# A change to a kernel

A Trainium2 kernel in Tile for eight cores. Each change is traced through the code before it is run; then its result is given, and at the end why.

## The inputs

From the reference program:

~~~python
D_MODEL = 1024
BATCH = 1
SEQ = 512
DEPTH = 1
GLA_HEADS = 4
GLA_DK = D_MODEL // 8
GLA_DV = D_MODEL // 4
GLA_GATE_RANK = 16
GLA_TAU = 16.0
GLA_CHUNK = 64
GLA_K_WIDTH = GLA_HEADS * GLA_DK
GLA_V_WIDTH = GLA_HEADS * GLA_DV
ATT_GROUPS = ((128, 1), (512, 4), (2048, 16))
ATT_HEADS_PER_GROUP = 8
ATT_HEAD_DIM = 64
ATT_BLOCK = 128
ROT_DIM = ATT_HEAD_DIM // 4
ROPE_THETA = 500000.0
ATT_QKV_WIDTH = len(ATT_GROUPS) * ATT_HEADS_PER_GROUP * ATT_HEAD_DIM
ATT_OUT_WIDTH = ATT_HEADS_PER_GROUP * ATT_HEAD_DIM
IN_SPLIT_SIZES = (GLA_K_WIDTH, GLA_K_WIDTH, GLA_V_WIDTH, GLA_V_WIDTH, GLA_GATE_RANK,
                  ATT_QKV_WIDTH, ATT_QKV_WIDTH, ATT_QKV_WIDTH, D_MODEL, D_MODEL)
IN_WIDTH = sum(IN_SPLIT_SIZES)
N_EXPERTS = 32
TOP_K = 4
EXPERT_FF = D_MODEL
SWIGLU_LIMIT = 7.0
SWIGLU_ALPHA = 1.702
MOE_BLOCK = 128
EPS = 1e-5
kernel_name = 'hybrid_gla_dilated_attn_moe'
_drawn_inputs = setup_float32
def setup_float32(seed: int = 0) -> dict:
    key = jax.random.key(0)
    ks = jax.random.split(key, 17)
    def nrm(k, shape, scale):
        return jax.random.normal(k, shape, jnp.float32) * scale
    return {
        'x': nrm(ks[0], (BATCH, SEQ, D_MODEL), 1.0),
        'norm_mix_g': 1.0 + nrm(ks[1], (DEPTH, D_MODEL), 0.02),
        'w_in': nrm(ks[2], (DEPTH, D_MODEL, IN_WIDTH), D_MODEL ** -0.5),
        'gla_gate_up': nrm(ks[3], (DEPTH, GLA_GATE_RANK, GLA_K_WIDTH), GLA_GATE_RANK ** -0.5),
        'gla_gate_bias': nrm(ks[4], (DEPTH, GLA_K_WIDTH), 0.1),
        'gla_norm_g': 1.0 + nrm(ks[5], (DEPTH, GLA_DV), 0.02),
        'w_branch_gla': nrm(ks[6], (DEPTH, GLA_V_WIDTH, D_MODEL), GLA_V_WIDTH ** -0.5),
        'w_branch_att': nrm(ks[7], (DEPTH, ATT_OUT_WIDTH, D_MODEL), ATT_OUT_WIDTH ** -0.5),
        'w_mix_out': nrm(ks[8], (DEPTH, D_MODEL, D_MODEL), D_MODEL ** -0.5),
        'norm_ffn_g': 1.0 + nrm(ks[9], (DEPTH, D_MODEL), 0.02),
        'router_w': nrm(ks[10], (DEPTH, D_MODEL, N_EXPERTS), D_MODEL ** -0.5),
        'router_b': nrm(ks[11], (DEPTH, N_EXPERTS), 0.01),
        'expert_w_gate_up': nrm(ks[12], (DEPTH, N_EXPERTS, D_MODEL, 2 * EXPERT_FF), D_MODEL ** -0.5),
        'expert_b_gate_up': nrm(ks[13], (DEPTH, N_EXPERTS, 2 * EXPERT_FF), 0.01),
        'expert_w_down': nrm(ks[14], (DEPTH, N_EXPERTS, EXPERT_FF, D_MODEL), EXPERT_FF ** -0.5),
        'expert_b_down': nrm(ks[15], (DEPTH, N_EXPERTS, D_MODEL), 0.01),
        'norm_final_g': 1.0 + nrm(ks[16], (D_MODEL,), 0.02),
    }
def setup_float32(seed=0):
    import zlib
    import numpy as np
    out = dict(_drawn_inputs(seed))
    spreads = {}
    factors = {'expert_b_gate_up': 8.0, 'expert_b_down': 8.0, 'norm_final_g': 2.859}
    for name, (base, spread) in spreads.items():
        noise = np.random.default_rng([zlib.crc32(name.encode()), seed]).standard_normal(out[name].shape)
        drawn = base * np.exp(spread * noise) if base else spread * noise
        out[name] = jnp.asarray(drawn.astype(out[name].dtype))
    for name, factor in factors.items():
        out[name] = (out[name] * factor).astype(out[name].dtype)
    return out
def setup_inputs():
    return {k: jnp.asarray(v).astype(jnp.bfloat16) for k, v in setup_float32(0).items()}
~~~

## The kernel

This version passes the check below. Parts that the changes do not touch are left out, as marked.

~~~python
import numpy as np
import ml_dtypes
from concourse import mybir
import concourse.bass as bass
BF = mybir.dt.bfloat16
F32 = mybir.dt.float32
FH = mybir.dt.float16
A = mybir.AluOpType
AF = mybir.ActivationFunctionType
RG = [list(range(8))]
EPS = 1e-5
CAP = 96
ALLC = ("core_a", "core_b", "hbm")
def input_shard_spec():
    return {
        "gla_gate_up": (None, None, ("core_a", "core_b")),
        "gla_gate_bias": (None, ("core_a", "core_b")),
        "gla_norm_g": (None, "hbm"),
        "w_branch_gla": (None, None, ALLC),
        "w_branch_att": (None, None, ALLC),
        "w_mix_out": (None, ALLC, None),
        "expert_w_gate_up": (None, ALLC, None, None),
        "expert_b_gate_up": (None, ALLC, None),
        "expert_w_down": (None, ALLC, None, None),
    }
def _tables():
    bf = ml_dtypes.bfloat16
    ident = np.eye(128, dtype=np.float32)
    ii = np.arange(128)
    NEG = -1e30
    q, k = ii[:, None], ii[None, :]
    g0 = np.concatenate([np.where(k >= q, 0.0, NEG), np.where(k <= q, 0.0, NEG)], 1)
    def dil(d):
        off = np.where((q - k) % d == 0, 0.0, NEG)
        dg = np.where(((q - k) % d == 0) & (k <= q), 0.0, NEG)
        return np.concatenate([off, off, off, dg], 1)
    masks = np.concatenate([g0, dil(4), dil(16)], 1)
    j, i = ii[:, None], ii[None, :]
    glam = ((j // 64 == i // 64) & (j <= i)).astype(np.float32)
    ustrict = (j < i).astype(np.float32)
    rot = np.zeros((128, 128), np.float32)
    for h in range(2):
        for m in range(8):
            rot[h * 64 + m + 8, h * 64 + m] = 1
            rot[h * 64 + m, h * 64 + m + 8] = 1
    cb = np.concatenate([rot, glam, ustrict, masks], 1).astype(bf)
    ident = ident.astype(bf)
    inv = 500000.0 ** (-np.arange(8, dtype=np.float32) * (2.0 / 16))
    ang = (np.arange(512, dtype=np.float32)[:, None] * inv[None, :]).astype(np.float32)
    c, s = np.cos(ang).T, np.sin(ang).T
    C = np.ones((64, 512), np.float32)
    S = np.zeros((64, 512), np.float32)
# ... lines 53 to 56 left out
    ct = np.tile(C, (2, 1)).astype(np.float16)
    st = np.tile(S, (2, 1)).astype(np.float32)
    return ident, cb, ct, st
def kernel(tc, ins, outs):
# ... lines 61 to 64 left out
    cb_d = nc.inline_tensor(cb_np, name="cb_tab")
# ... lines 66 to 70 left out
    w_in = ins["w_in"]
    def dma(o, i):
        return nc.sync.dma_start(out=o, in_=i)
    def tt(o, a, b, op, eng=None):
        return (eng or nc.vector).tensor_tensor(out=o, in0=a, in1=b, op=op)
    def ts(o, i, s1, op0, s2=None, op1=None, eng=None):
        kw = {} if op1 is None else dict(op1=op1)
        return (eng or nc.vector).tensor_scalar(out=o, in0=i, scalar1=s1, scalar2=s2, op0=op0, **kw)
    def stt(o, a, s, b, op0, op1, **kw):
        return nc.vector.scalar_tensor_tensor(out=o, in0=a, scalar=s, in1=b, op0=op0, op1=op1, **kw)
    def act(o, i, f, **kw):
        return nc.scalar.activation(out=o, in_=i, func=f, **kw)
    def mm(o, l, r, st, sp, **kw):
        return nc.tensor.matmul(o, lhsT=l, rhs=r, start=st, stop=sp, **kw)
    def exch(out_, in_, **kw):
        with tc.collective(replica_groups=RG, shared_outs=[out_], sems=1) as cc:
            (s,) = cc.sems
            inc = cc.remote_dma_broadcast_einops(out_, in_, remote_sem=s, **kw)
            return cc.wait_inc(s, inc, acquire=[out_]).ins
    import contextlib
    es = contextlib.ExitStack()
    with es:
        cst = es.enter_context(tc.sbuf_pool(name="cst", bufs=1))
# ... lines 94 to 98 left out
        def ps(shape=(128, 512), dt=F32):
            return pool[0].tile(list(shape), dt, tag="ps", name="ps")
        def bank(tag, bufs, esz):
            n = 2048 if tag == "t2" else {"b8": 8192, "b4": 4096, "t1": 1024}[tag]
            def f(shape, dt, name):
                return cst.tile(shape, dt, tag=tag, bufs=bufs, name=name)
            return f
        b8 = bank("b8", 2, 0)
        b4 = bank("b4", 4, 0)
        t2 = bank("t2", 5, 0)
        t1 = bank("t1", 3, 0)
        ones = cst.tile([128, 128], BF, name="ones")
        nc.vector.memset(ones[:], 1.0)
        xT = pe.tile([128, 8, 512], FH, name="xT")
        rmask = pe.tile([128, 512], BF, name="rmask")
        nc.vector.memset(rmask[:], 1.0)
        nc.vector.memset(rmask[:].rearrange("p (c i) -> p c i", i=64)[:, :, 0:1], 0.0)
        def warm(rhs, n):
            p = ps()
            for i in range(n):
                mm(p[:, 0:rhs.shape[-1]], ones[:], rhs, True, True)
        ident = cst.tile([128, 128], BF, name="ident")
        dma(ident[:], id_d[:])
        x_sb = pe.tile([128, 4, 1024], BF, name="x_sb", offset=0)
        for b in range(4):
            dma(x_sb[:, b, :], ins["x"][0, b * 128:(b + 1) * 128, :])
        vr = pe.tile([26, 128], BF, name="vr")
# ... lines 126 to 131 left out
        c64 = pid * 64
        def wload(dst, off, n):
            dma(dst, w_in[0, :, bass.ds(off, n)].rearrange("(k p) n -> p k n", p=128))
        R1 = 16384
        wV = pe.tile([128, 8, 464], BF, name="wV", offset=R1)
        wA = [pe.tile([128, 8, 128], BF, name="wA%d" % i, offset=R1 + 7424 + 2048 * i) for i in range(8)]
# ... lines 138 to 147 left out
        cb = cst.tile([128, 128], BF, name="ustr")
        rg = pe.tile([128, 256], BF, name="rg")
        dma(rg[:], cb_d[:, 0:256])
        rot, glam = rg[:, 0:128], rg[:, 128:256]
        ct = pe.tile([128, 512], FH, name="ct", offset=R2 + 2048)
        dma(ct[:], ct_d[:])
        st = pe.tile([128, 512], F32, name="st", offset=R2)
# ... lines 155 to 157 left out
        gup = pe.tile([16, 128], BF, name="gup")
# ... lines 159 to 161 left out
        masks = pe.tile([128, 1280], BF, name="masks")
# ... lines 163 to 167 left out
        xo = pe.tile([64, 1024], BF, name="xo")
# ... lines 169 to 177 left out
        rw_b = cst.tile([128, 8, 32], BF, name="rw_b")
        dma(rw_b[:], ins["router_w"][0].rearrange("(k p) n -> p k n", p=128))
        rb_b = cst.tile([64, 32], BF, name="rb_b")
        dma(rb_b[:], ins["router_b"][0:1, :].broadcast_to([64, 32]))
        bdn = cst.tile([32, 1024], BF, name="bdn")
        dma(bdn[:], ins["expert_b_down"][0])
        br = pe.tile([32, 256], BF, name="br")
        dma(br[:], ins["expert_b_gate_up"][0].rearrange("e (t n) -> (e t) n", n=256))
        def wsrc(e, i):
            return ins["expert_w_gate_up"][0, e, :, i * 1024:(i + 1) * 1024] if i < 2 else ins["expert_w_down"][0, e]
        def wtile(pool_, e, i, gate=None):
            t = pool_.tile([128, 8, 1024], BF, tag="w", name="w")
            src = wsrc(e, i)
            for q in range(4):
                if gate is not None:
                    with tc.issue_after(gate):
                        nc.gpsimd.tensor_copy(t[0:1, 2 * q, 0:1], ident[0:1, 0:1])
                dma(t[:, 2 * q:2 * q + 2], src[q * 256:(q + 1) * 256].rearrange("(k p) n -> p k n", p=128))
            return t
        wt = {}
# ... lines 198 to 200 left out
        identh = cst.tile([128, 128], FH, name="identh")
        mh1 = cst.tile([128, 1], F32, name="mh1")
        nc.vector.memset(mh1[:], -0.5)
        epst = cst.tile([128, 1], F32, name="epst")
        nc.vector.memset(epst[:], EPS)
        nc.scalar.preload_act_table_set("natural_log_exp_and_others")
        ssq = cst.tile([128, 4], F32, name="ssq")
        rss, xss, pts = [], [None] * 4, [None] * 4
        def x_sq(b):
            junk = pe.tile([128, 1024], BF, name="junk%d" % b, offset=12288 + 2048 * (b % 2))
            if b == 0:
                stt(junk[:], x_sb[:, b, :], 1.0, x_sb[:, b, :], A.mult, A.mult, accum_out=ssq[:, b:b + 1])
            else:
                act(junk[:], x_sb[:, b, :], AF.Square, accum_out=ssq[:, b:b + 1])
        def x_ts(b):
            rs = cst.tile([128, 1], F32, name="rs", bufs=4)
            ts(rs[:], ssq[:, b:b + 1], 1.0 / 1024, A.mult, EPS, A.add)
            nc.gpsimd.tensor_tensor(out=rs[:], in0=rs[:], in1=mh1[:], op=A.pow)
            rss.append(rs)
        def x_xs(b):
            xs = pe.tile([128, 1024], FH, name="xs%d" % b, offset=8192 + 2048 * (b % 2))
            ts(xs[:], x_sb[:, b, :], rss[b][:, 0:1], A.mult)
            p = ps(shape=(128, 1024), dt=FH)
            for k in range(8):
                nc.tensor.transpose(p[:, k * 128:(k + 1) * 128], xs[:, k * 128:(k + 1) * 128], identh[:])
            pts[b] = p
        def x_ev(b):
            pv = pts[b][:].rearrange("p (k j) -> p k j", k=8)
            tt(xT[:, 0:5, b * 128:(b + 1) * 128], pv[:, 0:5, :], gmix[:, 0:5].unsqueeze(2).broadcast_to([128, 5, 128]), A.mult)
            for k in range(5, 8):
                act(xT[:, k, b * 128:(b + 1) * 128], pv[:, k, :], AF.Copy, scale=gmix[:, k:k + 1])
        ET = mybir.EngineType
        with tc.manual_schedule(engines={ET.PE, ET.DVE, ET.Activation}):
# ... lines 234 to 239 left out
            vec = cst.tile([128, 26], F32, name="vec")
# ... lines 241 to 258 left out
        def proj(t):
            p = ps()
            for k in range(8):
                mm(p[:], wA[t][:, k, :], xT[:, k, :], k == 0, k == 7)
            return p
        roped = [None] * 3
        lows = [None] * 3
        def rope_tile(t):
            p = proj(t)
            raw = pe.tile([128, 512], FH, name="raw%d" % t, offset=R2 + 3072 + 1024 * (t % 2))
# ... lines 269 to 271 left out
            o = pe.tile([128, 512], FH, name="ro%d" % t)
            ta = pe.tile([128, 512], FH, name="ta")
# ... lines 274 to 276 left out
            lo = pe.tile([64, 512], FH, name="lo%d" % t)
# ... lines 278 to 280 left out
        avt = pe.tile([128, 4, 192], FH, name="avt")
        gvt = pe.tile([128, 4, 256], FH, name="gvt")
        glt = pe.tile([128, 4, 16], FH, name="glt")
# ... lines 284 to 293 left out
        glrT = pe.tile([16, 512], FH, name="glrT", offset=12288)
# ... lines 295 to 297 left out
        s32 = lambda name, i: pe.tile([128, 512], F32, name=name, offset=2048 * i)
# ... lines 299 to 305 left out
        lnb = cst.tile([128, 1], F32, name="lnb")
        nc.vector.memset(lnb[:], float(np.log(128.0 ** -0.5)))
        dec = pe.tile([128, 8], F32, name="dec")
# ... lines 309 to 315 left out
        qe = pe.tile([128, 512], BF, name="qe")
        ke = pe.tile([128, 512], BF, name="ke")
        kd = pe.tile([128, 512], BF, name="kd")
        ysa = t1([64, 512], FH, "ysa")
        oh = []
        def gla_k():
            p = proj(4)
            tt(ke[:], p[:], e2[:], A.mult)
            tt(kd[:].rearrange("p (c i) -> p c i", i=64), ke[:].rearrange("p (c i) -> p c i", i=64),
               dec[:].unsqueeze(2).broadcast_to([128, 8, 64]), A.mult)
            p = proj(3)
            tt(qe[:], p[:], e1[:], A.mult)
        def gla_state():
# ... lines 329 to 331 left out
            kdt = pe.tile([128, 4, 128], BF, name="kdt")
# ... lines 333 to 337 left out
            at = pe.tile([128, 512], BF, name="at")
# ... lines 339 to 342 left out
            stb = pe.tile([128, 7, 256], BF, name="stb", offset=12288)
            for n in range(7):
# ... lines 345 to 349 left out
                stf = pe.tile([128, 256], F32, name="stf", bufs=2)
# ... lines 351 to 365 left out
        def sigm(o, z, tmp):
            ts(tmp, z, -80.0, A.max)
            act(tmp, tmp, AF.Exp, scale=-1.0)
            act(tmp, tmp, AF.Ln, bias=1.0)
            act(o, tmp, AF.Exp, scale=-1.0)
        s32b = lambda name: pe.tile([128, 512], F32, name=name, offset={"gz": R1 + 7424 + 6144, "gs": R1 + 7424 + 8192, "rsd": R2, "gt": R2 + 3072}[name])
        gs, gz = s32b("gs"), s32b("gz")
        def gla_gr():
            p = proj(5)
            ts(gz[:], p[:], gng, A.mult)
            sigm(gs[:], p[:], gs[:])
            tt(gz[:], gz[:], gs[:], A.mult)
        def gla_out():
            ssp = ps()
            for half in (1, 0):
                sq = pe.tile([128, 512], BF, name="sq%d" % half, offset=R1 + 5120 + 1024 * half)
# ... lines 382 to 387 left out
            ysg = pe.tile([128, 512], FH, name="ysg")
# ... lines 389 to 392 left out
        def att(qb):
# ... lines 394 to 397 left out
            mx = pe.tile([128, 8], F32, name="mx", bufs=2)
            pr = pe.tile([128, 1280], FH, name="pr%d" % qb, offset=R1 + 2560 * (qb % 2))
            done = []
            base = 0
            for pi, gs_ in enumerate(parts):
                sc = pool[0].tile([128, 1024], F32, tag="sc", bufs=2, name="sc")
# ... lines 404 to 430 left out
            prT = pe.tile([128, 10, 128], FH, name="prT%d" % qb, offset=R1 + 7424 + 2560 * (qb % 2))
# ... lines 432 to 446 left out
        def gates():
            for t in (6, 7):
                p = proj(t)
                z = cst.tile([128, 512], FH, name="sg%d" % t)
                zt = s32b("gt")
                sigm(z[:], p[:], zt[:])
                sgs.append(z)
# ... lines 454 to 470 left out
        for two in range(2):
            nc.tensor.transpose(p[:, two * 32:two * 32 + 32], br[:, bass.ds(two, 128, step=2)], ident[0:32, 0:32])
        bgu = cst.tile([128, 2, 4, 8], F32, name="bgu")
        nc.vector.tensor_copy(bgu[:].rearrange("p a b c -> p (a b c)"), p[:, 0:64])
        rw = cst.tile([128, 8, 32], F32, name="rw")
        tt(rw[:], rw_b[:], gffn.unsqueeze(2).broadcast_to([128, 8, 32]), A.mult, eng=nc.gpsimd)
        rbf = cst.tile([64, 32], F32, name="rbf")
        nc.gpsimd.tensor_copy(rbf[:], rb_b[:])
        pe_cm.__exit__(None, None, None)
        wp2 = es.enter_context(tc.sbuf_pool(name="wp2", bufs=5, reuse_waits="tile"))
        wt[order[3]] = wtile(wp2, *order[3])
        wt[order[4]] = wtile(wp2, *order[4], gate=m1)
# ... lines 483 to 491 left out
        mga = cst.tile([128, 512], F32, name="mga")
# ... lines 493 to 495 left out
        for hf in range(2):
# ... lines 497 to 510 left out
        wt[order[5]] = wtile(wp2, *order[5], gate=m2)
        hT = cst.tile([128, 512], F32, name="hT")
        hnTb = t1([128, 512], FH, "hnTb")
        sp_ = ps()
        lp = ps()
        for hf in range(2):
            s_ = slice(hf * 256, hf * 256 + 256)
            hp = ps()
            mm(hp[:, 0:256], ident[:], xoT[:, s_], True, False)
            for s in range(8):
                mm(hp[:, 0:256], identh[:], rcv2[hf][:, s, :], False, s == 7)
            nc.vector.tensor_copy(hT[:, s_], hp[:, 0:256])
            sq2 = cst.tile([128, 256], BF, name="sq2", bufs=2)
            act(sq2[:], hT[:, s_], AF.Square)
            nc.vector.tensor_copy(hnTb[:, s_], hT[:, s_])
            for k in range(4):
                mm(sp_[0:64, 0:1], sq2[:, k * 64:(k + 1) * 64], ones[:, 0:1], hf == 0 and k == 0, hf == 1 and k == 3)
            for k in range(4):
                kk = hf * 4 + k
                mm(lp[0:64, 0:32], hT[:, kk * 64:(kk + 1) * 64], rw[:, kk, :], kk == 0, kk == 7)
        def rstd_of(sp, nm_):
            r = cst.tile([64, 1], F32, name=nm_)
            ts(r[:], sp[0:64, 0:1], 1.0 / 1024, A.mult, EPS, A.add)
            nc.gpsimd.tensor_tensor(out=r[:], in0=r[:], in1=mh1[0:64, :], op=A.pow)
            return r
        r2 = rstd_of(sp_, "r2")
# ... lines 537 to 541 left out
        lg = cst.tile([64, 32], F32, name="lg")
        stt(lg[:], lp[0:64, 0:32], r2[:, 0:1], rbf[:], A.mult, A.add)
        mx8 = cst.tile([64, 8], F32, name="mx8")
        nc.vector.max(out=mx8[:], in_=lg[:])
        nm = cst.tile([64, 1], F32, name="nm")
        ts(nm[:], mx8[:, 0:1], -1.0, A.mult)
        gex = cst.tile([64, 32], F32, name="gex")
        act(gex[:], lg[:], AF.Exp, bias=nm[:, 0:1])
        gsum = cst.tile([64, 2], F32, name="gsum")
        nc.vector.memset(mx8[:, 4:8], 3.0e38)
        lg2 = cst.tile([64, 32], F32, name="lg2")
        nc.vector.match_replace(out=lg2[:], in_to_replace=mx8[:], in_values=lg[:], imm_value=-3.0e38)
        msk = cst.tile([64, 32], F32, name="msk")
# ... lines 555 to 557 left out
        gd = cst.tile([64, 32], F32, name="gd")
        ts(gd[:], gex[:], gsum[:, 1:2], A.mult)
        ga = cst.tile([128, 4, 4], F32, name="ga")
        exch(ga[:], gd[:], rearrange="R (j p) (S e) -> S (R p) j e", sizes=dict(j=4, p=16))
        warm(hnTb[:], 16)
        hn_all = cst.tile([128, 4, 1024], FH, name="hn_all")
        m3 = exch(hn_all[:], hnk[:], repeat="R (j p) f -> S (R p) j f", sizes=dict(j=4, p=16))
        for n_ in range(6, 8):
            wt[order[n_]] = wtile(wp2, *order[n_], gate=m3)
        gdb = cst.tile([64, 32], BF, name="gdb")
        nc.vector.tensor_copy(gdb[:], gd[:])
        p = ps(dt=BF)
        nc.tensor.transpose(p[0:32, 0:64], gdb[:], ident[0:64, 0:64])
        gdT = cst.tile([32, 64], BF, name="gdT")
        nc.vector.tensor_copy(gdT[:], p[0:32, 0:64])
        pqs = [pool[0].tile([128, 1024], F32, tag="sc", bufs=2, name="pq%d" % i) for i in range(2)]
        for t_ in pqs:
            nc.vector.memset(t_[:], 0.0)
        for n_ in range(8, 12):
            wt[order[n_]] = wtile(wp if n_ < 11 else wp2, *order[n_])
        mk = cst.tile([128, 16], BF, name="mk")
        gav = ga[:].rearrange("p j e -> p (j e)")
        ts(mk[:], gav, 0.0, A.is_gt)
        pp = ps()
        mm(pp[:, 0:16], ustr[:], mk[:], True, False, skip_group_check=True)
        for sh in (1, 2, 3):
            mm(pp[:, 4 * sh:16], ones[:], mk[:, 0:16 - 4 * sh], False, False, skip_group_check=True)
        pos = cst.tile([128, 16], F32, name="pos")
        ts(pos[:], mk[:], -10000.0, A.mult, 10000.0, A.add)
        tt(pos[:], pos[:], pp[:, 0:16], A.add)
        for j in range(4):
            mm(pp[:, 16:20], ones[:], mk[:, 4 * j:4 * j + 4], False, j == 3, skip_group_check=True)
        cnt = cst.tile([1, 4], mybir.dt.int32, name="cnt")
        ts(cnt[:], pp[0:1, 16:20], 1.0, A.max, float(CAP), A.min)
        thr = cst.tile([1, 4, 5], F32, name="thr")
        for i in range(5):
            ts(thr[:, :, i], pp[0:1, 16:20], float(CAP * (i + 1)), A.is_gt)
        npf = cst.tile([1, 5], F32, name="npf")
        nc.vector.tensor_reduce(out=npf[:, 0:4], in_=thr[:], op=A.add, axis=mybir.AxisListType.X)
        nc.vector.tensor_reduce(out=npf[:, 4:5], in_=npf[:, 0:4], op=A.add, axis=mybir.AxisListType.X)
        npi = cst.tile([1, 5], mybir.dt.int32, name="npi")
        iot = cst.tile([128, CAP], FH, name="iot")
        nc.gpsimd.iota(iot[:], pattern=[[1, CAP]], base=0, channel_multiplier=0, allow_small_or_imprecise_dtypes=True)
        P = cst.tile([128, 4, 4, CAP], FH, name="P")
        for e in range(4):
            for j in range(4):
                ts(P[:, j, e, :], iot[:], pos[:, j * 4 + e:j * 4 + e + 1], A.is_equal)
        xg = b8([128, 8, 4, CAP], BF, "xg")
        for eh in range(2):
            for k in range(8):
                p = ps()
                for j in range(4):
                    mm(p[:, 0:2 * CAP], hn_all[:, j, k * 128:(k + 1) * 128], P[:, j, 2 * eh:2 * eh + 2, :].rearrange("p e s -> p (e s)"), j == 0, j == 3)
                o = xg[:, k, 2 * eh:2 * eh + 2, :].rearrange("p e s -> p (e s)")
                if k % 2:
                    ts(o, p[:, 0:2 * CAP], gffn[:, k:k + 1], A.mult)
                else:
                    act(o, p[:, 0:2 * CAP], AF.Copy, scale=gffn[:, k:k + 1])
        srs = [nc.tensor.shape_register(e) for e in range(4)]
        regs = [nc.tensor.value_load(cnt[0:1, e:e + 1], min_val=1, max_val=CAP) for e in range(4)]
        nc.tensor.move_shape(srs, [((1, regs[e]), (1, 1), (1, 1), (1, 1)) for e in range(4)])
        PT = [t2([CAP, 2, 512], FH, "PT") for _ in range(2)]
        ysb = b8([CAP, 4, 1024], BF, "ysb")
        def pgt(e, dst=None):
            pgm = cst.tile([128, 4, CAP], FH, name="pgm", bufs=2)
            for j in range(4):
                c = j * 4 + e
                ts(pgm[:, j, :], iot[:], pos[:, c:c + 1], A.is_equal, gav[:, c:c + 1], A.mult)
            p = ps(dt=FH)
            for j in range(4):
                nc.tensor.transpose(p[0:CAP, j * 128:(j + 1) * 128], pgm[:, j, :], identh[:])
            nc.scalar.copy(PT[e // 2][:, e % 2, :] if dst is None else dst, p[0:CAP, :])
        def gate_up(e, w=None, xs_=None):
            aT = []
            dyn = (lambda ap: ap.shape_from_register(srs[e])) if w is None else (lambda ap: ap)
            w = w or [wt[e, 0], wt[e, 1]]
            xs_ = xg[:, :, e, :] if xs_ is None else xs_
            for q in range(2):
                pq = pqs[q]
                for two in (0, 1):
                    for f in range(4):
                        ft = q * 4 + f
                        for k in range(8):
                            mm(dyn(pq[:, two * 512 + f * CAP:two * 512 + (f + 1) * CAP]), w[q][:, k, bass.ds(f * 256 + two, 128, step=2)], dyn(xs_[:, k, :]), k == 0, k == 7)
                pgu = [pq[:, 0:512], pq[:, 512:1024]]
                m_ = lambda name, bufs: cst.tile([128, 4, CAP], FH if name != "ub" else BF, name=name, tag=name, bufs=bufs)
                pv = lambda p: p[:, 0:4 * CAP].rearrange("p (f s) -> p f s", f=4)
                bb = lambda two: bgu[:, two, e, q * 4:q * 4 + 4].unsqueeze(2).broadcast_to([128, 4, CAP])
                gb = cst.tile([128, 4, CAP], F32, name="gb", bufs=1)
                tt(gb[:], pv(pgu[0]), bb(0), A.add)
                ts(gb[:], gb[:], 7.0, A.min)
                gl = m_("gl", 2)
                act(gl[:], gb[:], AF.Sigmoid, scale=1.702)
                ub = cst.tile([128, 4, CAP], F32, name="ub", bufs=1)
                tt(ub[:], pv(pgu[1]), bb(1), A.add)
                ts(ub[:], ub[:], 7.0, A.min, -7.0, A.max)
                a_ = m_("aT", 4)
                tt(gb[:], gb[:], gl[:], A.mult)
                stt(a_[:], ub[:], 1.0, gb[:], A.add, A.mult)
                aT.append(a_)
            return aT
        def down(e, aT, w=None, dst=None):
            w = w or wt[e, 2]
            dst = ysb[:, e, :] if dst is None else dst
            for hh in range(2):
                p = ps()
                for f in range(8):
                    last = mm(p[0:CAP, :], aT[f // 4][:, f % 4, :], w[:, f, hh * 512:(hh + 1) * 512], f == 0, f == 7)
                cp = nc.scalar.copy if hh else nc.vector.tensor_copy
                cp(dst[:, hh * 512:(hh + 1) * 512], p[0:CAP, :])
            return last.ins
        prev = None
        for e in range(4):
            cur = gate_up(e)
            pgt(e)
            if prev is not None:
                late = down(e - 1, prev)
            prev = cur
        npc = nc.gpsimd.tensor_copy(npi[:], npf[:])
        tc.add_manual_dep(npc.ins, late.name, mybir.DependencyInfo(mybir.DependencyClass.Sync, mybir.DependencyReason.DATA), reason="late")
        nov = nc.values_load(npi[0:1, 4:5], min_val=0, max_val=20)
        down(3, prev)
        acc = b8([128, 8, 512], BF, "acc")
        nc.vector.memset(acc[:], 0.0)
        with tc.If(nov > 0):
            xf = t2([128, 8, CAP], BF, "xf")
            yf = t2([CAP, 1024], BF, "yf")
            PTf = t1([CAP, 512], FH, "PTf")
            af = t2([128, 8, CAP], FH, "af")
            Pf = cst.tile([128, 4, CAP], FH, name="pgm", bufs=2)
            Pg = cst.tile([128, 4, CAP], FH, name="pgm", bufs=2)
            gb = cst.tile([128, 4, CAP], F32, name="gb", bufs=1)
            ub = cst.tile([128, 4, CAP], F32, name="ub", bufs=1)
            gl = cst.tile([128, 4, CAP], FH, name="gl", tag="gl", bufs=2)
            wg = wp.tile([128, 8, 1024], BF, tag="w", name="w")
            wd = wp.tile([128, 8, 1024], BF, tag="w", name="w")
            pgc = cst.tile([128, 8], F32, name="pgc")
            posc, gatc = pgc[:, 0:4], pgc[:, 4:8]
            sel = lambda t, e: t.rearrange("p (j e) -> p j e", e=4)[:, :, bass.ds(e, 1)]
            with tc.For_i(0, 4, 1) as e:
                np_e = nc.values_load(npi[0:1, bass.ds(e, 1)], min_val=0, max_val=5)
                nc.vector.tensor_copy(posc.unsqueeze(2), sel(pos[:], e))
                nc.vector.tensor_copy(gatc.unsqueeze(2), sel(gav, e))
                with tc.For_i(0, np_e, 1):
                    dma(wd[:], ins["expert_w_down"][0, bass.ds(e, 1)].rearrange("o (k p) n -> p (o k) n", p=128))
                    ts(posc, posc, -float(CAP), A.add)
                    for j in range(4):
                        ts(Pf[:, j, :], iot[:], posc[:, j:j + 1], A.is_equal)
                        ts(Pg[:, j, :], iot[:], posc[:, j:j + 1], A.is_equal, gatc[:, j:j + 1], A.mult)
                    with tc.For_i(0, 2, 1) as kh:
                        for k in range(4):
                            p = ps()
                            for j in range(4):
                                mm(p[:, 0:CAP], hn_all[:, j, bass.ds(kh * 512 + k * 128, 128)], Pf[:, j, :], j == 0, j == 3)
                            ts(xf[:, bass.ds(kh * 4 + k, 1), :].rearrange("p o s -> p (o s)"), p[:, 0:CAP], gffn[:, bass.ds(kh * 4 + k, 1)], A.mult)
                    with tc.For_i(0, 2, 1) as q:
                        dma(wg[:], ins["expert_w_gate_up"][0, bass.ds(e, 1), :, bass.ds(q * 1024, 1024)].rearrange("o (k p) n -> p (o k) n", p=128))
                        pq = pqs[0]
                        for two in (0, 1):
                            for f in range(4):
                                for k in range(8):
                                    mm(pq[:, two * 512 + f * CAP:two * 512 + (f + 1) * CAP], wg[:, k, bass.ds(f * 256 + two, 128, step=2)], xf[:, k, :], k == 0, k == 7)
                        pv = lambda p: p[:, 0:4 * CAP].rearrange("p (f s) -> p f s", f=4)
                        bgv = bgu[:].rearrange("p a e t -> p a (e t)")
                        bb = lambda two: bgv[:, two, bass.ds(e * 8 + q * 4, 4)].unsqueeze(2).broadcast_to([128, 4, CAP])
                        tt(gb[:], pv(pq[:, 0:512]), bb(0), A.add)
                        ts(gb[:], gb[:], 7.0, A.min)
                        act(gl[:], gb[:], AF.Sigmoid, scale=1.702)
                        tt(ub[:], pv(pq[:, 512:1024]), bb(1), A.add)
                        ts(ub[:], ub[:], 7.0, A.min, -7.0, A.max)
                        tt(gb[:], gb[:], gl[:], A.mult)
                        stt(af[:, bass.ds(q * 4, 4), :], ub[:], 1.0, gb[:], A.add, A.mult)
                    p = ps(dt=FH)
                    for j in range(4):
                        nc.tensor.transpose(p[0:CAP, j * 128:(j + 1) * 128], Pg[:, j, :], identh[:])
                    nc.scalar.copy(PTf[:], p[0:CAP, :])
                    for hh in range(2):
                        p = ps()
                        for f in range(8):
                            mm(p[0:CAP, :], af[:, f, :], wd[:, f, hh * 512:(hh + 1) * 512], f == 0, f == 7)
                        nc.scalar.copy(yf[:, hh * 512:(hh + 1) * 512], p[0:CAP, :])
                    for k in range(8):
                        p = ps()
                        mm(p[:], yf[:, k * 128:(k + 1) * 128], PTf[:], True, True)
                        tt(acc[:, k, :], acc[:, k, :], p[:], A.add)
        rcv4 = []
        for hf in range(2):
            snd4 = b4([128, 8, 4, 64], BF, "snd4")
            for d in range(4):
                k = hf * 4 + d
                p = ps()
                for e in range(4):
                    mm(p[:], ysb[:, e, k * 128:(k + 1) * 128], PT[e // 2][:, e % 2, :], e == 0, e == 3)
                src = p[:].rearrange("p (j r q) -> p j r q", j=4, r=8)
                dst = snd4[:, :, d, :].rearrange("p r (j q) -> p j r q", j=4)
                tt(dst, src, acc[:, k, :].rearrange("p (j r q) -> p j r q", j=4, r=8), A.add)
            r_ = b4([128, 8, 256], BF, "rcv4")
            exch(r_[:], snd4[:].rearrange("p r d j -> p r (d j)"), rearrange="R p S f -> S p R f")
            rcv4.append(r_)
        h2b = t1([128, 512], BF, "h2b")
        sp4 = ps()
        for hf in range(2):
            s_ = slice(hf * 256, hf * 256 + 256)
            fp = ps()
            for k in range(4):
                kk = hf * 4 + k
                mm(fp[:, k * 64:(k + 1) * 64], bdn[:, kk * 128:(kk + 1) * 128], gdT[:], k == 0, False, skip_group_check=True)
            for s in range(8):
                mm(fp[:, 0:256], ident[:], rcv4[hf][:, s, :], False, s == 7, skip_group_check=True)
            h2 = cst.tile([128, 256], F32, name="h2", bufs=1)
            tt(h2[:], fp[:, 0:256], hT[:, s_], A.add)
            sq4 = cst.tile([128, 256], BF, name="sq2", bufs=2)
            act(sq4[:], h2[:], AF.Square)
            v3 = lambda ap: ap.rearrange("p (k j) -> p k j", k=4)
            tt(v3(h2b[:, s_]), v3(h2[:]), gfin[:, hf * 4:hf * 4 + 4].unsqueeze(2).broadcast_to([128, 4, 64]), A.mult)
            for k in range(4):
                mm(sp4[0:64, 0:1], sq4[:, k * 64:(k + 1) * 64], ones[:, 0:1], hf == 0 and k == 0, hf == 1 and k == 3)
        r4 = rstd_of(sp4, "r4")
        p = ps(shape=(128, 1024), dt=BF)
        for k in range(8):
            nc.tensor.transpose(p[0:64, k * 128:(k + 1) * 128], h2b[:, k * 64:(k + 1) * 64], ident[:])
        ob = t2([64, 1024], BF, "ob")
        for hf in range(2):
            s_ = slice(hf * 512, hf * 512 + 512)
            if hf:
                ts(ob[:, s_], p[0:64, s_], r4[:, 0:1], A.mult)
            else:
                act(ob[:, s_], p[0:64, s_], AF.Copy, scale=r4[:, 0:1])
            oall = b4([128, 4, 512], BF, "oall")
            exch(oall[:], ob[:, s_], repeat="R (j p) f -> S (R p) j f", sizes=dict(j=4, p=16))
            for j in range(4):
                eng = nc.sync if j % 2 else nc.scalar
                eng.dma_start(out=out[0].rearrange("(r j p) f -> j r p f", r=8, j=4)[j, :, :, s_], in_=oall[:, j, :])
~~~

## The check

Each version is built for the chip and then run in the instruction-level simulator with its race detector on. The run must end, and the outputs must be finite and agree with the reference within bounds. A version can fail by a data race, a semaphore race, a deadlock, NaN or inf, wrong values, a read of memory that it has not written, or a refusal by the build. The simulator fills memory that was never written with NaN and refuses most reads of bytes that still belong to an earlier tile. Tile gives a tile its slot at its first write; tiles of one tag take their slots in the order in which the code first writes them, while other ready work may be reordered; a deadlock over slots is found when the kernel is built.

## Change 1, to the kernel above

~~~diff
--- before.py
+++ after.py
@@ -38,12 +38,13 @@
     j, i = ii[:, None], ii[None, :]
     glam = ((j // 64 == i // 64) & (j <= i)).astype(np.float32)
     ustrict = (j < i).astype(np.float32)
+    gsel = np.concatenate([(ii[None, :64] == (jj * 16 + ii % 16)[:, None]) for jj in range(4)], 1).astype(np.float32)
     rot = np.zeros((128, 128), np.float32)
     for h in range(2):
         for m in range(8):
             rot[h * 64 + m + 8, h * 64 + m] = 1
             rot[h * 64 + m, h * 64 + m + 8] = 1
-    cb = np.concatenate([rot, glam, ustrict, masks], 1).astype(bf)
+    cb = np.concatenate([rot, glam, ustrict, masks, gsel], 1).astype(bf)
     ident = ident.astype(bf)
     inv = 500000.0 ** (-np.arange(8, dtype=np.float32) * (2.0 / 16))
     ang = (np.arange(512, dtype=np.float32)[:, None] * inv[None, :]).astype(np.float32)
@@ -522,7 +523,7 @@
             nc.vector.tensor_copy(hT[:, s_], hp[:, 0:256])
             sq2 = cst.tile([128, 256], BF, name="sq2", bufs=2)
             act(sq2[:], hT[:, s_], AF.Square)
-            nc.vector.tensor_copy(hnTb[:, s_], hT[:, s_])
+            tt(hnTb[:, s_].rearrange("p (k j) -> p k j", k=4), hT[:, s_].rearrange("p (k j) -> p k j", k=4), gffn[:, hf * 4:hf * 4 + 4].unsqueeze(2).broadcast_to([128, 4, 64]), A.mult)
             for k in range(4):
                 mm(sp_[0:64, 0:1], sq2[:, k * 64:(k + 1) * 64], ones[:, 0:1], hf == 0 and k == 0, hf == 1 and k == 3)
             for k in range(4):
@@ -570,6 +571,12 @@
         nc.tensor.transpose(p[0:32, 0:64], gdb[:], ident[0:64, 0:64])
         gdT = cst.tile([32, 64], BF, name="gdT")
         nc.vector.tensor_copy(gdT[:], p[0:32, 0:64])
+        gfr = t2([64, 1024], BF, "gfr")
+        dma(gfr[:], ins["norm_final_g"].rearrange("(o d) -> o d", o=1).broadcast_to([64, 1024]))
+        gsel = t1([128, 256], BF, "gsel")
+        dma(gsel[:], cb_d[:, 1664:1920])
+        idf = t1([128, 128], F32, "idf")
+        nc.gpsimd.tensor_copy(idf[:], ident[:])
         pqs = [pool[0].tile([128, 1024], F32, tag="sc", bufs=2, name="pq%d" % i) for i in range(2)]
         for t_ in pqs:
             nc.vector.memset(t_[:], 0.0)
@@ -589,6 +596,24 @@
             mm(pp[:, 16:20], ones[:], mk[:, 4 * j:4 * j + 4], False, j == 3, skip_group_check=True)
         cnt = cst.tile([1, 4], mybir.dt.int32, name="cnt")
         ts(cnt[:], pp[0:1, 16:20], 1.0, A.max, float(CAP), A.min)
+        iot = cst.tile([128, CAP], FH, name="iot")
+        nc.gpsimd.iota(iot[:], pattern=[[1, CAP]], base=0, channel_multiplier=0, allow_small_or_imprecise_dtypes=True)
+        P = cst.tile([128, 4, 4, CAP], BF, name="P")
+        for e in range(4):
+            for j in range(4):
+                ts(P[:, j, e, :], iot[:], pos[:, j * 4 + e:j * 4 + e + 1], A.is_equal)
+        srs = [nc.tensor.shape_register(e) for e in range(4)]
+        regs = [nc.tensor.value_load(cnt[0:1, e:e + 1], min_val=1, max_val=CAP) for e in range(4)]
+        nc.tensor.move_shape(srs, [((1, regs[e]), (1, 1), (1, 1), (1, 1)) for e in range(4)])
+        xg = b8([128, 8, 4, CAP], BF, "xg")
+        for e in range(4):
+            for kh in range(2):
+                p = ps()
+                for k in range(4):
+                    for j in range(4):
+                        mm(p[:, k * CAP:(k + 1) * CAP].shape_from_register(srs[e]), hn_all[:, j, (kh * 4 + k) * 128:(kh * 4 + k + 1) * 128], P[:, j, e, :].shape_from_register(srs[e]), j == 0, j == 3)
+                cp = nc.vector.tensor_copy if kh else nc.scalar.copy
+                cp(xg[:, kh * 4:kh * 4 + 4, e, :], p[:, 0:4 * CAP].rearrange("p (k s) -> p k s", k=4))
         thr = cst.tile([1, 4, 5], F32, name="thr")
         for i in range(5):
             ts(thr[:, :, i], pp[0:1, 16:20], float(CAP * (i + 1)), A.is_gt)
@@ -596,26 +621,6 @@
         nc.vector.tensor_reduce(out=npf[:, 0:4], in_=thr[:], op=A.add, axis=mybir.AxisListType.X)
         nc.vector.tensor_reduce(out=npf[:, 4:5], in_=npf[:, 0:4], op=A.add, axis=mybir.AxisListType.X)
         npi = cst.tile([1, 5], mybir.dt.int32, name="npi")
-        iot = cst.tile([128, CAP], FH, name="iot")
-        nc.gpsimd.iota(iot[:], pattern=[[1, CAP]], base=0, channel_multiplier=0, allow_small_or_imprecise_dtypes=True)
-        P = cst.tile([128, 4, 4, CAP], FH, name="P")
-        for e in range(4):
-            for j in range(4):
-                ts(P[:, j, e, :], iot[:], pos[:, j * 4 + e:j * 4 + e + 1], A.is_equal)
-        xg = b8([128, 8, 4, CAP], BF, "xg")
-        for eh in range(2):
-            for k in range(8):
-                p = ps()
-                for j in range(4):
-                    mm(p[:, 0:2 * CAP], hn_all[:, j, k * 128:(k + 1) * 128], P[:, j, 2 * eh:2 * eh + 2, :].rearrange("p e s -> p (e s)"), j == 0, j == 3)
-                o = xg[:, k, 2 * eh:2 * eh + 2, :].rearrange("p e s -> p (e s)")
-                if k % 2:
-                    ts(o, p[:, 0:2 * CAP], gffn[:, k:k + 1], A.mult)
-                else:
-                    act(o, p[:, 0:2 * CAP], AF.Copy, scale=gffn[:, k:k + 1])
-        srs = [nc.tensor.shape_register(e) for e in range(4)]
-        regs = [nc.tensor.value_load(cnt[0:1, e:e + 1], min_val=1, max_val=CAP) for e in range(4)]
-        nc.tensor.move_shape(srs, [((1, regs[e]), (1, 1), (1, 1), (1, 1)) for e in range(4)])
         PT = [t2([CAP, 2, 512], FH, "PT") for _ in range(2)]
         ysb = b8([CAP, 4, 1024], BF, "ysb")
         def pgt(e, dst=None):
@@ -628,7 +633,7 @@
                 nc.tensor.transpose(p[0:CAP, j * 128:(j + 1) * 128], pgm[:, j, :], identh[:])
             nc.scalar.copy(PT[e // 2][:, e % 2, :] if dst is None else dst, p[0:CAP, :])
         def gate_up(e, w=None, xs_=None):
-            aT = []
+            aT, late = [], None
             dyn = (lambda ap: ap.shape_from_register(srs[e])) if w is None else (lambda ap: ap)
             w = w or [wt[e, 0], wt[e, 1]]
             xs_ = xg[:, :, e, :] if xs_ is None else xs_
@@ -636,11 +641,11 @@
                 pq = pqs[q]
                 for two in (0, 1):
                     for f in range(4):
-                        ft = q * 4 + f
                         for k in range(8):
-                            mm(dyn(pq[:, two * 512 + f * CAP:two * 512 + (f + 1) * CAP]), w[q][:, k, bass.ds(f * 256 + two, 128, step=2)], dyn(xs_[:, k, :]), k == 0, k == 7)
+                            m_i = mm(dyn(pq[:, two * 512 + f * CAP:two * 512 + (f + 1) * CAP]), w[q][:, k, bass.ds(f * 256 + two, 128, step=2)], dyn(xs_[:, k, :]), k == 0, k == 7)
+                late = late or m_i.ins
                 pgu = [pq[:, 0:512], pq[:, 512:1024]]
-                m_ = lambda name, bufs: cst.tile([128, 4, CAP], FH if name != "ub" else BF, name=name, tag=name, bufs=bufs)
+                m_ = lambda name, bufs: cst.tile([128, 4, CAP], FH if name == "gl" else BF, name=name, tag=name, bufs=bufs)
                 pv = lambda p: p[:, 0:4 * CAP].rearrange("p (f s) -> p f s", f=4)
                 bb = lambda two: bgu[:, two, e, q * 4:q * 4 + 4].unsqueeze(2).broadcast_to([128, 4, CAP])
                 gb = cst.tile([128, 4, CAP], F32, name="gb", bufs=1)
@@ -655,35 +660,42 @@
                 tt(gb[:], gb[:], gl[:], A.mult)
                 stt(a_[:], ub[:], 1.0, gb[:], A.add, A.mult)
                 aT.append(a_)
-            return aT
-        def down(e, aT, w=None, dst=None):
-            w = w or wt[e, 2]
-            dst = ysb[:, e, :] if dst is None else dst
-            for hh in range(2):
-                p = ps()
-                for f in range(8):
-                    last = mm(p[0:CAP, :], aT[f // 4][:, f % 4, :], w[:, f, hh * 512:(hh + 1) * 512], f == 0, f == 7)
-                cp = nc.scalar.copy if hh else nc.vector.tensor_copy
-                cp(dst[:, hh * 512:(hh + 1) * 512], p[0:CAP, :])
-            return last.ins
+            return aT, late
+        def down(e, aT, sc=None):
+            w = wt[e, 2]
+            yT = t2([128, 8, CAP], BF, "yT")
+            for h in range(2):
+                p = ps() if sc is None else sc[0][:, h * 512:(h + 1) * 512]
+                for d in range(4):
+                    dt = h * 4 + d
+                    for f in range(8):
+                        mm(p[:, d * CAP:(d + 1) * CAP].shape_from_register(srs[e]), w[:, f, dt * 128:(dt + 1) * 128], aT[f // 4][:, f % 4, :].shape_from_register(srs[e]), f == 0, f == 7)
+                cp = nc.scalar.copy if h else nc.vector.tensor_copy
+                cp(yT[:, h * 4:h * 4 + 4, :].rearrange("p d s -> p (d s)"), p[:, 0:4 * CAP])
+            for h in range(2):
+                p = ps() if sc is None else sc[1][:, h * 512:(h + 1) * 512]
+                for d in range(4):
+                    mm(p[0:CAP, d * 128:(d + 1) * 128], yT[:, h * 4 + d, :], ident[:], True, True)
+                cp = nc.scalar.copy if h else nc.vector.tensor_copy
+                cp(ysb[:, e, h * 512:(h + 1) * 512], p[0:CAP, :])
         prev = None
         for e in range(4):
-            cur = gate_up(e)
+            cur, late = gate_up(e)
             pgt(e)
             if prev is not None:
-                late = down(e - 1, prev)
+                down(e - 1, prev)
             prev = cur
         npc = nc.gpsimd.tensor_copy(npi[:], npf[:])
         tc.add_manual_dep(npc.ins, late.name, mybir.DependencyInfo(mybir.DependencyClass.Sync, mybir.DependencyReason.DATA), reason="late")
         nov = nc.values_load(npi[0:1, 4:5], min_val=0, max_val=20)
-        down(3, prev)
-        acc = b8([128, 8, 512], BF, "acc")
-        nc.vector.memset(acc[:], 0.0)
+        acc = b8([128, 4, 1024], BF, "acc")
+        nc.vector.memset(acc[:, 0:2], 0.0)
+        nc.gpsimd.memset(acc[:, 2:4], 0.0)
         with tc.If(nov > 0):
-            xf = t2([128, 8, CAP], BF, "xf")
-            yf = t2([CAP, 1024], BF, "yf")
+            xf = b4([128, 8, CAP], BF, "xf")
+            yf = b4([CAP, 1024], BF, "yf")
             PTf = t1([CAP, 512], FH, "PTf")
-            af = t2([128, 8, CAP], FH, "af")
+            af = b4([128, 8, CAP], FH, "af")
             Pf = cst.tile([128, 4, CAP], FH, name="pgm", bufs=2)
             Pg = cst.tile([128, 4, CAP], FH, name="pgm", bufs=2)
             gb = cst.tile([128, 4, CAP], F32, name="gb", bufs=1)
@@ -709,7 +721,7 @@
                             p = ps()
                             for j in range(4):
                                 mm(p[:, 0:CAP], hn_all[:, j, bass.ds(kh * 512 + k * 128, 128)], Pf[:, j, :], j == 0, j == 3)
-                            ts(xf[:, bass.ds(kh * 4 + k, 1), :].rearrange("p o s -> p (o s)"), p[:, 0:CAP], gffn[:, bass.ds(kh * 4 + k, 1)], A.mult)
+                            nc.vector.tensor_copy(xf[:, bass.ds(kh * 4 + k, 1), :].rearrange("p o s -> p (o s)"), p[:, 0:CAP])
                     with tc.For_i(0, 2, 1) as q:
                         dma(wg[:], ins["expert_w_gate_up"][0, bass.ds(e, 1), :, bass.ds(q * 1024, 1024)].rearrange("o (k p) n -> p (o k) n", p=128))
                         pq = pqs[0]
@@ -738,51 +750,61 @@
                         nc.scalar.copy(yf[:, hh * 512:(hh + 1) * 512], p[0:CAP, :])
                     for k in range(8):
                         p = ps()
-                        mm(p[:], yf[:, k * 128:(k + 1) * 128], PTf[:], True, True)
-                        tt(acc[:, k, :], acc[:, k, :], p[:], A.add)
+                        o_ = acc[:, k // 2, k % 2 * 512:k % 2 * 512 + 512]
+                        mm(p[:], PTf[:, k // 2 * 128:k // 2 * 128 + 128], yf[:, k % 2 * 512:k % 2 * 512 + 512], True, True)
+                        tt(o_, o_, p[:], A.add)
         rcv4 = []
+        pc = [ps() for _ in range(4)]
+        def comb(p, j, es_, hf, st, sp):
+            for e in es_:
+                mm(p[:], PT[e // 2][:, e % 2, j * 128:(j + 1) * 128], ysb[:, e, hf * 512:(hf + 1) * 512], st and e == es_[0], sp and e == es_[-1])
+        for j in range(4):
+            comb(pc[j], j, (0, 1, 2), 0, True, False)
+        for j in range(4):
+            mm(pc[j][:], ident[:], acc[:, j, 0:512], False, False)
+        down(3, prev, pqs)
         for hf in range(2):
-            snd4 = b4([128, 8, 4, 64], BF, "snd4")
-            for d in range(4):
-                k = hf * 4 + d
-                p = ps()
-                for e in range(4):
-                    mm(p[:], ysb[:, e, k * 128:(k + 1) * 128], PT[e // 2][:, e % 2, :], e == 0, e == 3)
-                src = p[:].rearrange("p (j r q) -> p j r q", j=4, r=8)
-                dst = snd4[:, :, d, :].rearrange("p r (j q) -> p j r q", j=4)
-                tt(dst, src, acc[:, k, :].rearrange("p (j r q) -> p j r q", j=4, r=8), A.add)
-            r_ = b4([128, 8, 256], BF, "rcv4")
-            exch(r_[:], snd4[:].rearrange("p r d j -> p r (d j)"), rearrange="R p S f -> S p R f")
+            snd4 = b4([128, 4, 512], BF, "snd4")
+            for j in range(4):
+                if hf == 0:
+                    p = pc[j]
+                    comb(p, j, (3,), 0, False, True)
+                else:
+                    p = ps()
+                    comb(p, j, (0, 1, 2, 3), 1, True, j > 1)
+                    if j < 2:
+                        mm(p[:], ident[:], acc[:, j, 512:1024], False, True)
+                if hf and j > 1:
+                    tt(snd4[:, j, :], p[:], acc[:, j, 512:1024], A.add)
+                else:
+                    (nc.vector.tensor_copy if j % 2 else nc.scalar.copy)(snd4[:, j, :], p[:])
+            r_ = b4([128, 4, 512], BF, "rcv4")
+            exch(r_[:], snd4[:], rearrange="R (S p) j f -> S (R p) j f", sizes=dict(p=16))
             rcv4.append(r_)
-        h2b = t1([128, 512], BF, "h2b")
-        sp4 = ps()
+        ob = t2([64, 1024], BF, "ob")
+        ss4 = cst.tile([64, 4], F32, name="ss4")
+        fps = []
         for hf in range(2):
-            s_ = slice(hf * 256, hf * 256 + 256)
+            s_ = slice(hf * 512, hf * 512 + 512)
             fp = ps()
+            fps.append(fp)
+            mm(fp[0:64, :], gdT[:], bdn[:, s_], True, False)
             for k in range(4):
                 kk = hf * 4 + k
-                mm(fp[:, k * 64:(k + 1) * 64], bdn[:, kk * 128:(kk + 1) * 128], gdT[:], k == 0, False, skip_group_check=True)
-            for s in range(8):
-                mm(fp[:, 0:256], ident[:], rcv4[hf][:, s, :], False, s == 7, skip_group_check=True)
-            h2 = cst.tile([128, 256], F32, name="h2", bufs=1)
-            tt(h2[:], fp[:, 0:256], hT[:, s_], A.add)
-            sq4 = cst.tile([128, 256], BF, name="sq2", bufs=2)
-            act(sq4[:], h2[:], AF.Square)
-            v3 = lambda ap: ap.rearrange("p (k j) -> p k j", k=4)
-            tt(v3(h2b[:, s_]), v3(h2[:]), gfin[:, hf * 4:hf * 4 + 4].unsqueeze(2).broadcast_to([128, 4, 64]), A.mult)
-            for k in range(4):
-                mm(sp4[0:64, 0:1], sq4[:, k * 64:(k + 1) * 64], ones[:, 0:1], hf == 0 and k == 0, hf == 1 and k == 3)
-        r4 = rstd_of(sp4, "r4")
-        p = ps(shape=(128, 1024), dt=BF)
-        for k in range(8):
-            nc.tensor.transpose(p[0:64, k * 128:(k + 1) * 128], h2b[:, k * 64:(k + 1) * 64], ident[:])
-        ob = t2([64, 1024], BF, "ob")
+                mm(fp[0:64, k * 128:(k + 1) * 128], hT[:, kk * 64:(kk + 1) * 64], idf[:], False, False)
         for hf in range(2):
             s_ = slice(hf * 512, hf * 512 + 512)
-            if hf:
-                ts(ob[:, s_], p[0:64, s_], r4[:, 0:1], A.mult)
-            else:
-                act(ob[:, s_], p[0:64, s_], AF.Copy, scale=r4[:, 0:1])
+            for j in range(4):
+                mm(fps[hf][0:64, :], gsel[:, j * 64:(j + 1) * 64], rcv4[hf][:, j, :], False, j == 3)
+            act(ob[:, s_], fps[hf][0:64, :], AF.Square, scale=1.0 / 32, accum_out=ss4[:, hf:hf + 1])
+            if hf == 0:
+                ts(ss4[:, 2:3], ss4[:, 0:1], EPS, A.add)
+        tt(ss4[:, 3:4], ss4[:, 1:2], ss4[:, 2:3], A.add)
+        r4 = cst.tile([64, 1], F32, name="r4")
+        nc.gpsimd.tensor_tensor(out=r4[:], in0=ss4[:, 3:4], in1=mh1[0:64, :], op=A.pow)
+        for hf in range(2):
+            s_ = slice(hf * 512, hf * 512 + 512)
+            stt(ob[:, s_], fps[hf][0:64, :], r4[:, 0:1], gfr[:, s_], A.mult, A.mult)
             oall = b4([128, 4, 512], BF, "oall")
             exch(oall[:], ob[:, s_], repeat="R (j p) f -> S (R p) j f", sizes=dict(j=4, p=16))
             for j in range(4):
~~~

### Trace

1. Hunks in order.
 - `_tables`: adds `gsel` [128,256], so `cb` widens from 1664 to 1920 columns.
 - `hnTb` now carries `gffn`.
 - New tiles: `gfr` (t2), `gsel` and `idf` (t1).
 - The gather moves before `thr`. `P` becomes BF, and the loop is per expert with `shape_from_register(srs[e])` into `ps()` tiles.
 - `gate_up` returns `late`, and `aT` becomes BF.
 - `down` makes `yT` with dynamic matmuls, then transposes it into `ysb`.
 - `acc` becomes [128,4,1024]; the overflow tiles `xf`, `yf` and `af` move to b4.
 - The combine becomes token-major in `pc`; `down(3)` runs in `pqs`; the exchange is rearranged.
 - The tail becomes token-major with `gsel`, `ss4` and `gfr`.

2. Table. Widths are rot 128, glam 128, ustrict 128 and masks 256+512+512 = 1280, sum 1664. `cb_d[:, 1664:1920]` is therefore exactly `gsel`. Row p of block jj is one at column jj*16 + p%16. The exchange `"R (S p) j f -> S (R p) j f"` puts token j*128+S*16+p of source R at partition R*16+p of core S, and its local token is j*16+p. The selection sums over R correctly.

3. Gate gain. `hnTb` is hT times `gffn`. The router still uses `hT` and `rw`, which already holds `gffn`. Both gather sites drop their own `gffn` multiplication, the overflow one by `nc.vector.tensor_copy(xf[...])`. The gain is applied once. The lines that make `hnk` are left out.

4. Tag t2, 5 slots. `gfr`, PT and PT live long; that leaves two slots for `yT` of e = 0, 1, 2, 3, then `ob`. Each `yT` ends with its own transposes, so slots free up in turn; `xf`, `yf` and `af` have left this tag. Tag t1, 3 slots: `hnTb` ends at its last reads, while `gsel` and `idf` stay, so `PTf` can take a third slot. Tag b8, 2 slots: `xg`, `ysb`, then `acc` in the slot of `xg` after gate_up(3). Nothing cyclic appears in the printed lines.

5. Shape registers. `move_shape` now stands before the gather on the tensor queue, after `value_load` of `cnt`, and `cnt` is written by `ts(cnt[:], pp[0:1, 16:20], 1.0, A.max, float(CAP), A.min)`. So srs[e] holds the expert's count between 1 and 96 before the first dynamic gather matmul.

6. Gather, e=0, kh=0. `p = ps()` is a fresh tile of one bank. For k=0 the matmuls write `p[:, 0:96].shape_from_register(srs[0])`. With a count of, say, 64 they write columns 0..63; k=1 writes 96..159, k=2 192..255, k=3 288..351. Then `cp(xg[:, kh * 4:kh * 4 + 4, e, :], p[:, 0:4 * CAP]...)` reads all 384 columns. Question: who writes 64..95, 160..191, 256..287 and 352..383 of this tile? No memset on `p` is printed, and no static matmul goes there. The start flag does not help: the Trainium skill's PSUM page says `first_mm` clears only the has_written bits, and bytes that the matmul does not write keep their old data.

7. Could all counts be 96? There are 512 tokens times 4 choices, 2048 assignments over 32 experts, mean 64. If every count were at least 96 there would have to be 3072. Some expert on some core therefore has a count below 96, whatever the routing. On that core the copy reads bytes left from whichever tile held the slot before.

8. Contrast with `gate_up`. It writes dynamically into `pqs`, and `nc.vector.memset(t_[:], 0.0)` covers all 1024 columns of both tiles first. Its full read `pv(pgu[0])` therefore sees only bytes written under that same tile. The gather's `ps()` tiles have no such line.

9. Are the stale values harmful as numbers? `gate_up` reads only the live columns of `xg` through `dyn(xs_[:, k, :])`, so padding from the gather is never multiplied. In `down`, `yT` padding becomes rows of `ysb` past the count, and those meet PT rows that are zero, because no position equals such a slot. Finite garbage would vanish. The numerical result would therefore survive; the check, however, refuses the read of another tile's bytes itself.

10. `down(0..2)` repeat the pattern: `p = ps()`, dynamic matmuls into `p[:, d * CAP:(d + 1) * CAP]`, then `cp(yT[...], p[:, 0:4 * CAP])`. The transposes back write 4 x 128 columns on 96 partitions statically and are read as `p[0:CAP, :]`, which is covered. `down(3, prev, pqs)` uses the memset tiles, so that call is covered throughout.

11. Accumulation groups. In the gather each k finishes its four j before the next k starts, so a start clearing the bank's bits harms no open group. `pc[j]` starts at e=0 over all 512 columns, adds e=1, 2, then `acc`, then e=3 with stop; the four tiles are separate banks. `fp[0:64, :]` starts with the full-width bias matmul, and the `hT` by `idf` and `gsel` terms add to it.

12. Operand legality. GpSimd touches only SBUF in `idf`, `memset(acc[:, 2:4])` and the pow. `down` has K=128, M=128 and N of at most 96. `comb` has K=96, M=128, N=512, one bank. BF and FH operands were already mixed in the overflow matmul of `yf` and `PTf`.

13. Tail values. Square with scale 1/32 gives x²/1024, summed per half into `ss4`; EPS is added once, and the power -0.5 gives the rstd. `ob` first holds the squares and is then overwritten by `stt` with `gfr`. The arithmetic agrees with the old form.

14. `late` is now the last q=0 matmul of gate_up(3), which precedes `nov` and does not wait on it. That closes the deadlock question for the manual dependency.

15. Weighing. Layout, slots, bits and arithmetic hold in the printed lines. The full-width evacuation of dynamically written, uncleared `ps()` tiles is forced by the counts on every schedule, and the gather meets it first. The forecast is a refused read of bytes that still hold an earlier tile's data; the remaining doubt is how finely the simulator tracks a slot's owner.

Verdict before the run: it reads memory that it has not written, or goes out of bounds (chance of passing: 30 in 100).

### Result

The version read memory that it had not written, or went out of bounds.

~~~text
concourse.bass_interp.WorkerFailure: Worker process crashed during simulation: 1 (exit code 1), 2 (exit code 1), 3 (exit code 1), 4 (exit code 1), 5 (exit code 1), 6 (exit code 1), 7 (exit code 1), 8 (exit code 1)
Worker 1 raised RuntimeError: Attempt to read data for psum tensor ps_1149 (id: 76) accessed memory that's potentially conflicting with
- ps_888 (line 101, id: 63)
- ps_917 (line 101, id: 68)
- ps_964 (line 101, 
~~~

## Trying a fix

Steps 6 and 10 found it: `ps_1149` is read where bytes still belong to `ps_888`, `ps_917` and `ps_964` (line 101, the list is cut). The gather's `p` and `down`'s first `p` for e = 0 to 2 each need a full-width write first.

~~~diff
--- before.py
+++ after.py
@@ -610,4 +610,5 @@
             for kh in range(2):
                 p = ps()
+                nc.vector.memset(p[:, 0:4 * CAP], 0.0)
                 for k in range(4):
                     for j in range(4):
@@ -667,4 +668,6 @@
             for h in range(2):
                 p = ps() if sc is None else sc[0][:, h * 512:(h + 1) * 512]
+                if sc is None:
+                    nc.vector.memset(p[:, 0:4 * CAP], 0.0)
                 for d in range(4):
                     dt = h * 4 + d
~~~

Each memset writes all 384 columns that the copy later reads, and the starting matmuls overwrite only the live ones. The padding becomes zero, as in `pqs`, and no tile is added. `down(3, prev, pqs)` keeps its cleared tiles. The remaining risk lies in later parts that the run never reached: the partial-width sums into `fp` and the accumulation groups in the four `pc` tiles held across `down(3)`. Chance of passing: 77 in 100.

The patched version passed the check.

The patched version passes, and its memsets cure the read. The printed part of the message does not say which copy was refused, in the gather or in `down`, and no run shows whether both memsets were needed. The price is 14 VectorE memsets that the matmuls into those tiles wait for; full-width static matmuls would also cover the columns. Of the forecast's "The padding becomes zero, as in `pqs`", the last part is false: `pqs` is cleared once, so its padding may hold an earlier expert's sums. The patched version was not run on a chip.

## Why change 1 failed

The rule comes from the task's check: most reads of bytes that still belong to an earlier tile are refused, such a copy's among them, whatever the program does with the values. Before the change these lines were safe, because the gather wrote and read the same static `p[:, 0:2 * CAP]`, and `down` wrote statically all of the `p[0:CAP, :]` that it read; only `pqs` took dynamic widths, after a memset.

On a chip (not run), the failing version's `xg` padding is skipped by `dyn(xs_[:, k, :])`. Its `yT` padding, however, reaches `ysb` rows that `comb` multiplies by zero rows of PT: finite leftovers vanish, but an Inf or NaN bit pattern would not, so harm is not settled.

The trace in hindsight. The forecast was right, and steps 6 to 8 decided it.

Step 9's "The numerical result would therefore survive" holds only for finite leftovers, as the sentence before it says; zero times Inf or NaN is NaN.

Step 12's "K=128, M=128 and N of at most 96" fits only the dynamic matmuls of `down`; its identity matmuls have M=96 and N=128, which is also within the limits.

Step 3 left `hnk` open, and step 4 judged slots only from printed lines. The failing run settles step 15's doubt: the simulator tracks owners finely enough to refuse this read. The patched version's pass bears out the rest for these inputs: the build found no deadlock over slots, and the token-major combine and the tail agree with the reference within the bounds.

To carry over. When a matmul's width comes from a shape register and a fixed-width copy reads its PSUM tile, check that every column read was written under that same tile before the copy; the columns past the live width can be covered, for instance, by a memset ahead of the matmuls.
